# A change to a kernel

A Trainium2 kernel in Tile for eight cores. Each change is traced through the code before it is run; then its result is given, and at the end why.

## The inputs

From the reference program:

~~~python
D_MODEL = 1024
BATCH = 1
SEQ = 512
DEPTH = 1
HEAD_DIM = 64
RWKV_HEADS = 8
ATTN_HEADS = 8
RWKV_WIDTH = RWKV_HEADS * HEAD_DIM
ATTN_WIDTH = ATTN_HEADS * HEAD_DIM
D_MIX = RWKV_WIDTH + ATTN_WIDTH
DECAY_RANK = 64
ICLR_RANK = 64
MOBA_BLOCK = 256
MOBA_TOPK = 3
Q_CHUNK = 32
RMS_EPS = 1e-6
GN_EPS = 64e-5
NEG = -1e30
N_RWKV_COLS = 3 * RWKV_WIDTH + DECAY_RANK + ICLR_RANK
N_ATTN_COLS = 3 * ATTN_WIDTH
D_IN_PROJ = N_RWKV_COLS + N_ATTN_COLS + D_MIX
RWKV_SPLITS = (RWKV_WIDTH, 2 * RWKV_WIDTH, 3 * RWKV_WIDTH, 3 * RWKV_WIDTH + DECAY_RANK)
kernel_name = "hymba_rwkv7_moba_alibi_sandwich"
_drawn_inputs = setup_float32
def setup_float32(seed: int = 0) -> dict:
    key = jax.random.key(0)
    ks = jax.random.split(key, 16)
    L, D = DEPTH, D_MODEL
    nrm = jax.random.normal
    return {
        "x": nrm(ks[0], (BATCH, SEQ, D), jnp.float32),
        "g_pre": 1.0 + 0.05 * nrm(ks[1], (L, D), jnp.float32),
        "w_in": nrm(ks[2], (L, D, D_IN_PROJ), jnp.float32) * D ** -0.5,
        "tshift_mu": jax.random.uniform(ks[3], (L, N_RWKV_COLS), jnp.float32),
        "w0": jax.random.uniform(ks[4], (L, RWKV_WIDTH), jnp.float32, -6.0, 1.0),
        "w2": nrm(ks[5], (L, DECAY_RANK, RWKV_WIDTH), jnp.float32) * 0.5 * DECAY_RANK ** -0.5,
        "a0": 0.1 * nrm(ks[6], (L, RWKV_WIDTH), jnp.float32),
        "a2": nrm(ks[7], (L, ICLR_RANK, RWKV_WIDTH), jnp.float32) * 0.5 * ICLR_RANK ** -0.5,
        "k_k": 0.85 + 0.05 * nrm(ks[8], (L, RWKV_WIDTH), jnp.float32),
        "k_a": 1.0 + 0.05 * nrm(ks[9], (L, RWKV_WIDTH), jnp.float32),
        "r_k": 0.1 * nrm(ks[10], (L, RWKV_HEADS, HEAD_DIM), jnp.float32),
        "lnx_w": 1.0 + 0.05 * nrm(ks[11], (L, RWKV_WIDTH), jnp.float32),
        "lnx_b": 0.02 * nrm(ks[12], (L, RWKV_WIDTH), jnp.float32),
        "w_out": nrm(ks[13], (L, D_MIX, D), jnp.float32) * D_MIX ** -0.5,
        "g_post": 1.0 + 0.05 * nrm(ks[14], (L, D), jnp.float32),
    }
def setup_float32(seed=0):
    import zlib
    import numpy as np
    out = dict(_drawn_inputs(seed))
    spreads = {}
    factors = {'w2': 3.408, 'lnx_b': 4.393}
    for name, (base, spread) in spreads.items():
        noise = np.random.default_rng([zlib.crc32(name.encode()), seed]).standard_normal(out[name].shape)
        drawn = base * np.exp(spread * noise) if base else spread * noise
        out[name] = __import__('jax').numpy.asarray(drawn.astype(out[name].dtype))
    for name, factor in factors.items():
        out[name] = (out[name] * factor).astype(out[name].dtype)
    return out
def setup_inputs():
    return {k: jnp.asarray(v).astype(jnp.bfloat16) for k, v in setup_float32(0).items()}
~~~

## The kernel

This version passes the check below. Parts that the changes do not touch are left out, as marked.

~~~python
import numpy as np
import ml_dtypes
import concourse.bass as bass
from concourse import mybir
AX = ("core_a", "core_b", "hbm")
BF = mybir.dt.bfloat16
FH = mybir.dt.bfloat16
F32 = mybir.dt.float32
ACTF = mybir.ActivationFunctionType
ALU = mybir.AluOpType
T, D, HD, C = 512, 1024, 64, 64
DEC = float(np.exp(-0.5) / 2.0)
NEG = -1e30
RMS_EPS, GN_EPS = 1e-6, 64e-5
GROUPS = [list(range(8))]
# ... lines 16 to 27 left out
def _consts():
# ... lines 29 to 38 left out
    c["mD"] = up.T & same8
    c["mM"] = up.T & same64 & ~same8
    c["mS"] = up & same64
    c["mI"] = (p[:, None] <= p[None]) & same64
    c["neg"] = np.where(p[None] > p[:, None], NEG, 0.0)
    c["negT"] = np.where(p[:, None] > p[None], NEG, 0.0)
    c["II"] = np.vstack([np.eye(64)] * 2)
    tri = np.zeros((128, 2, 65))
    for b in range(2):
        tri[64 * b:64 * b + 64, b, 1:] = np.triu(np.ones((64, 64)))
    c["tri"] = tri.reshape(128, 130)
    c["mh"] = np.repeat((p[:, None] // 64 == np.arange(2)[None]).astype(float), 64, axis=1)
    names, offs, o = [], {}, 0
    for k, v in c.items():
        offs[k] = (o, v.shape[1])
        o += v.shape[1]
    return np.concatenate([np.asarray(v, dtype=np.float64) for v in c.values()], axis=1).astype(ml_dtypes.bfloat16), offs
def kernel(tc, ins, outs):
    nc = tc.nc
    x, win_d, wout_d, out = ins["x"], ins["w_in"], ins["w_out"], outs[0]
    carr, coff = _consts()
    cdram = nc.inline_tensor(carr, name="cst")
    s_ = np.arange(512)
    al = np.stack([np.stack([np.where(s_ >= 256, 256.0, 0.0), s_ % 256]) * 2.0 ** -(h + 1) for h in range(8)])
    idd = nc.inline_tensor(np.eye(128).astype(ml_dtypes.bfloat16), name="idd")
    alib = nc.inline_tensor(al.reshape(16, 512).astype(ml_dtypes.bfloat16), name="alib")
    rmp = nc.inline_tensor(np.tile(np.arange(65) - 64.0, 4)[None].astype(ml_dtypes.bfloat16), name="rmp")
    with nc.allow_low_precision(reason="bf16 factors"), tc.sbuf_pool(name="sb", bufs=1) as sb, tc.psum_pool(name="ps", bufs=1) as pp:
        def S(shape, dt=BF, name=None):
            return sb.tile(shape, dt, name=name)
        xt = [S([128, 1024], BF, f"xt{i}") for i in range(4)]
        id_t = S([128, 128], BF, "id_t")
        g8 = S([8, 128], BF, "g8")
        cst = S([128, carr.shape[1]], BF, "cst_sb")
        def cs(k, p0=0, p1=128):
            if k == "ident":
                return id_t[p0:p1, :]
            o, n = coff[k]
            return cst[p0:p1, o:o + n]
        def wsrc(base):
            return win_d[0, :, bass.ds(pid * 64 + base, 64)].rearrange("(kt p) c -> p kt c", p=128)
        L = nc.sync.dma_start
        for i in range(4):
            L(out=xt[i][:], in_=x[0, 128 * i:128 * i + 128, :])
        wwd = S([128, 8, 128], BF, "wwd")
        L(out=wwd[:], in_=win_d[0, :, 1536:1664].rearrange("(kt p) c -> p kt c", p=128))
        L(out=id_t[:], in_=idd[:, :])
        L(out=g8[:], in_=ins["g_pre"][0, :].rearrange("(k p) -> k p", p=128))
        pid = nc.sync.partition_id()
        mu = ins["tshift_mu"]
        pvA = S([4, 128], BF, "pvA")
        L(out=pvA[3:4, :], in_=mu[0:1, 1536:1664])
        for half in range(2):
            L(out=pvA[0:3, 64 * half:64 * half + 64], in_=mu[0, 0:1536].rearrange("(j c) -> j c", c=512)[:, bass.ds(pid * 64, 64)])
        wk = [S([128, 8, 64], BF, f"wk{g}") for g in range(3)]
        for g, base in enumerate([512, 0, 1024]):
            L(out=wk[g][:], in_=wsrc(base))
        w2a = S([65, 64], BF, "w2a")
        L(out=w2a[0:64, :], in_=ins["w2"][0, :, :])
        L(out=w2a[64:65, :], in_=ins["w0"][0:1, :])
        a2a = S([128, 64], BF, "a2a")
        L(out=a2a[64:128, :], in_=ins["a2"][0, :, :])
        pvB = S([6, 128], BF, "pvB")
        for row, s0 in enumerate([ins["k_k"][0:1, :], ins["a0"][0:1, :], ins["k_a"][0:1, :], ins["r_k"][0, 0:1, :], ins["lnx_w"][0:1, :], ins["lnx_b"][0:1, :]]):
            L(out=pvB[row:row + 1, 0:64], in_=s0)
        ramp = S([1, 260], BF, "ramp")
        L(out=ramp[:], in_=rmp[:, :])
        L(out=cst[:], in_=cdram[:, :])
        kat = S([66, 512], BF, "kat")
        qat = S([66, 512], BF, "qat")
        wq = S([128, 8, 320], BF, "wq")
        for n, base in enumerate([1664, 2176, 2688, 3200, 3712]):
            L(out=wq[:, :, 64 * n:64 * n + 64], in_=wsrc(base))
        L(out=kat[64:66, :], in_=alib[bass.ds(pid * 2, 2), :])
        xr = S([128, 2, 256], BF, "xr")
        gpB = S([128, 256], BF, "gpB")
        for q in range(4):
            qs, qc = slice(32 * q, 32 * q + 32), slice(256 * q, 256 * q + 256)
            L(out=xr[qs], in_=x[0, :, qc].rearrange("(h t) c -> t h c", h=2)[bass.ds(pid * 32, 32)])
            L(out=gpB[qs, :], in_=ins["g_post"][0:1, qc].broadcast_to([32, 256]))
        wo = S([128, 8, 1024], BF, "wo")
        L(out=wo[0:64], in_=wout_d[0, 0:512, :].rearrange("(h p) c -> p h c", p=64))
        L(out=wo[64:128], in_=wout_d[0, 512:1024, :].rearrange("(h p) c -> p h c", p=64))
        mm = nc.tensor.matmul
        act = nc.scalar.activation
        V, G, A_ = nc.vector, nc.gpsimd, nc.scalar
        ET = mybir.EngineType
# ... lines 126 to 132 stand in the diff
        ones = S([1, 64], BF, "ones")
        V.memset(ones[:], 1.0)
        mhalf = S([128, 4], F32, "mhalf")
        V.memset(mhalf[:], -0.5)
        V.memset(qat[64:66, :], 1.0)
        gne = S([128, 1], F32, "gne")
        G.memset(gne[:], GN_EPS)
        rme = S([128, 1], F32, "rme")
        G.memset(rme[:], 4 * RMS_EPS)
        def warm(n, name):
            wp = PS([128, 512], F32, name, "a")
            for _ in range(n):
                mm(wp[:], lhsT=zer[:, 0:128], rhs=zer[:], start=True, stop=True)
        gT = S([128, 8], F32, "gT")
        xT = [S([128, 514], BF, f"xT{kt}") for kt in range(8)]
        for kt in range(8):
            G.memset(xT[kt][:, 0:2], 0.0)
        ssa = [S([128, 1], F32, f"ssa{i}") for i in range(4)]
        ssv = [S([128, 1], F32, f"ssv{i}") for i in range(4)]
        rs = [S([128, 1], F32, f"rs{i}") for i in range(4)]
        sqj = [S([128, 512], BF, f"sqj{i}") for i in range(2)]
        xh = [S([128, 1024], BF, f"xh{i}") for i in range(4)]
        mc = S([128, 4], F32, "mc")
        mc1 = S([128, 4], F32, "mc1")
        pc = S([128, 6], F32, "pc")
        bd1s = S([128, 128], BF, "bd1s")
        pch = S([128, 6], F32, "pch")
        pch1 = S([128, 6], F32, "pch1")
        wdm = [S([128, 256], BF, f"wdm{h}") for h in range(2)]
        thw = [S([65, 256], BF, f"thw{h}") for h in range(2)]
        for h in range(2):
            G.memset(thw[h][64:65, :], 1.0)
        wdt = [S([128, 256], BF, f"wdt{h}") for h in range(2)]
        th = S([128, 4, 64], BF, "th")
        ta = S([128, 256], BF, "ta")
        Ep = S([128, 4, 65], BF, "Ep")
        En = S([128, 4, 65], BF, "En")
        sqk, kkn, bm, kmul, kb, kp, nb, Bt, Kt = (S([128, 256], BF, n) for n in ("sqk", "kkn", "bm", "kmul", "kb", "kp2", "nb", "Bt", "Kt"))
        n2c = S([128, 4], F32, "n2c")
        rin = S([128, 4], BF, "rin")
        Q = S([128, 2, 3, 128], BF, "Q")
        quadf = S([128, 128], F32, "quadf")
        v4 = lambda t: t[:].rearrange("p (a b c) -> p a b c", a=2, b=2)
        e4 = lambda t, o: t[:, :, o:o + 64].rearrange("p (a b) c -> p a b c", a=2)
        qv = Q[:].rearrange("p a q (b c) -> p a q b c", b=2)
        pt, pm = {}, {}
        def sumsq(i):
            act(sqj[0][:], xt[i][:, 0:512], ACTF.Square, scale=1.0 / 32.0, accum_out=ssa[i][:])
            V.scalar_tensor_tensor(sqj[1][:], xt[i][:, 512:1024], 1.0 / 1024.0, xt[i][:, 512:1024], ALU.mult, ALU.mult, accum_out=ssv[i][:])
            V.tensor_scalar(ssv[i][:], ssv[i][:], ssa[i][:], RMS_EPS, ALU.add, ALU.add)
            G.tensor_tensor(rs[i][:], ssv[i][:], mhalf[:, 0:1], ALU.pow)
        def tps(hf, kt):
            return (tp0, tp1)[hf][kt // 4][:, kt % 4]
        def norm(i):
            V.tensor_scalar(xh[i][:], xt[i][:], rs[i][:], None, ALU.mult)
            for kt in range(8):
                nc.tensor.transpose(tps(i // 2, kt)[:, 128 * (i % 2):128 * (i % 2) + 128], xh[i][:, 128 * kt:128 * kt + 128], ident)
        def evac(hf, kts, eng):
            for kt in kts:
                o = xT[kt][:, 2 + 256 * hf:258 + 256 * hf]
                if eng is V:
# ... lines 194 to 200 stand in the diff
                mm(wdp[:], lhsT=wwd[:, kt, :], rhs=xT[kt][:, 1 + 256 * h:258 + 256 * h], start=n == 0, stop=n == 7)
        def wd_mix(h):
            act(wdt[h][:], pt["wd", h][:, 1:257], ACTF.Copy, scale=col(mc1, 3))
            V.scalar_tensor_tensor(wdm[h][:], pt["wd", h][:, 0:256], col(mc, 3), wdt[h][:], ALU.mult, ALU.add)
            act(thw[h][0:64, :], wdm[h][0:64, :], ACTF.Tanh)
        def proj(g, name, ns=range(8)):
            if g not in pt:
                pt[g] = PS([128, 257], F32, name)
            for n in ns:
                for h in range(2):
                    mm(pt[g][H2[h], :], lhsT=wk[g][:, KT[n], :], rhs=xT[KT[n]][:, 1 + 256 * h:258 + 256 * h], start=n == 0, stop=n == 7)
        def mix_a(g, prm, name):
            pm[g] = S([128, 256], BF, name + "t"), S([128, 256], BF, name + "m")
            act(pm[g][0][:], pt[g][:, 1:257], ACTF.Copy, scale=col(mc1, prm))
        def mix_b(g, prm):
            V.scalar_tensor_tensor(pm[g][1][:], pt[g][:, 0:256], col(mc, prm), pm[g][0][:], ALU.mult, ALU.add)
            return pm[g][1]
        DT = [S([128, 2, 128], BF, f"DT{h}") for h in range(2)]
        Dm = [S([128, 2, 128], BF, f"Dm{h}") for h in range(2)]
        Mm = [S([128, 2, 128], BF, f"Mm{h}") for h in range(2)]
        YT = [S([128, 2, 128], BF, f"YT{h}") for h in range(2)]
        BM = [S([128, 2, 256], BF, f"BM{h}") for h in range(2)]
        LakT = [S([128, 2, 128], BF, f"LakT{h}") for h in range(2)]
# ... lines 224 to 235 stand in the diff
            norm(0)
            gT_p = PS([128, 8], BF, "gTp", "a")
            nc.tensor.transpose(gT_p[:], g8[:], cs("ident", 0, 8)[:, 0:8])
            warm(2, "warm1")
            sumsq(2)
            V.tensor_copy(gT[:], gT_p[:])
# ... lines 242 to 257 stand in the diff
                    G.tensor_copy(Q[:, i2, 2, 64 * j:64 * j + 64], cs("II"))
            G.tensor_copy(quadf[:], cs("quad"))
            wd_mm(0)
            wd_mix(0)
            wd_mm(1)
            wd_mix(1)
            pvU_p = PS([128, 6], BF, "pvUp", "a")
            proj(0, "kp")
            mix_a(0, 1, "kp")
            proj(1, "rp")
            mix_a(1, 0, "rp")
            nc.tensor.transpose(pvU_p[:], pvB[:], cs("ident", 0, 6)[:, 0:6])
            V.tensor_copy(pc[:], pvU_p[:])
# ... lines 271 to 283 stand in the diff
            V.tensor_scalar(kkn[:], km[:], col(pc, 0), None, ALU.mult)
            cu = PS([128, 260], F32, "cu")
            for h in range(2):
                mm(cu[H2[h], :], lhsT=ones[:], rhs=ramp[:], start=True, stop=False)
# ... lines 288 to 308 stand in the diff
            V.tensor_tensor(qv[:, :, 0], v4(kkn), e4(Ep, 0), ALU.mult)
            V.tensor_tensor(v4(Bt), v4(nb), e4(En, 1), ALU.mult)
# ... lines 311 to 318 stand in the diff
                    mm(P3[h][:, i2, :], lhsT=Q[H2[h], i2, 0, :], rhs=Bt[H2[h], cc], start=True, stop=True)
                    mm(P1[h][:, i2, :], lhsT=Bt[H2[h], cc], rhs=rq, start=True, stop=True)
            def gram2(h):
                P2.append(PS([128, 2, 256], F32, f"P2{h}"))
                for i2 in range(2):
                    cc = slice(128 * i2, 128 * i2 + 128)
                    rq = Q[H2[h], i2, 0:2, :].rearrange("p a b -> p (a b)")
                    mm(P2[h][:, i2, :], lhsT=Kt[H2[h], cc], rhs=rq, start=True, stop=True)
            gram(0)
            gram(1)
            for h in range(2):
                V.tensor_tensor(Dm[h][:], P3[h][:], mb("mD"), ALU.mult)
                V.tensor_tensor(DT[h][:], P1[h][:, :, 0:128], mb("mDT"), ALU.mult)
# ... lines 332 to 386 stand in the diff
            vcp = [PS([128, 2, 64], F32, f"vcp{h}") for h in range(2)]
            for h in range(2):
# ... lines 389 to 549 stand in the diff
            ysq = S([128, 256], BF, f"ysq{h}")
            yP = S([128, 256], BF, f"yP{h}")
            t1 = S([128, 256], BF, f"t1{h}")
            lnv = S([128, 256], F32, f"lnv{h}")
            rg = S([128, 256], BF, f"rg{h}")
            act(ysq[hp, :], yps[h][hp, :], ACTF.Square, scale=0.125)
            V.tensor_tensor(yP[hp, :], yps[h][hp, :], Pg[hp, :], ALU.mult)
            var = PS([128, 256], F32, f"var{h}", "r")
            mm(var[hp, :], lhsT=cs("bd1", 64 * h, 64 * h + 64)[:, hp], rhs=ysq[hp, :], start=True, stop=True)
            act(lnv[hp, :], var[hp, :], ACTF.Ln, bias=gne[hp, :])
            act(rg[hp, :], lnv[hp, :], ACTF.Exp, scale=-0.5)
            V.tensor_tensor(t1[hp, :], yP[hp, :], rg[hp, :], ALU.mult)
            V.tensor_tensor(ysh[h][0:64, :], t1[hp, :], Qg[hp, :], ALU.add)
        def exchange(h):
            yalls[h] = yall = S([128, 8, 32], BF, f"yall{h}")
            with tc.collective(replica_groups=GROUPS, shared_outs=[yall[:]], sems=1) as cc:
                (rv,) = cc.sems
                inc = cc.remote_dma_broadcast_einops(yall[:], ysh[h][:].rearrange("p (s f) -> p s f", s=8), remote_sem=rv, rearrange="R p S f -> S p R f")
                cc.wait_inc(rv, inc, acquire=[yall[:]])
        def tail(h):
            yall = yalls[h]
            op = PS([128, 256], F32, f"op{h}", "r")
            for j in range(8):
                for q in range(4):
                    mm(op[32 * q:32 * q + 32, :], lhsT=yall[:, j, :], rhs=wo[:, j, 256 * q:256 * q + 256], start=j == 0, stop=j == 7, tile_position=(0, 32 * q))
# ... lines 575 to 581 stand in the diff
            orr = S([128, 1], F32, f"orr{h}")
            act(orr[:], ol[:], ACTF.Exp, scale=-0.5)
            res = S([128, 256], F32, f"res{h}")
            V.scalar_tensor_tensor(res[:], op[:], orr[:], gpB[:], ALU.mult, ALU.mult)
            fin = S([128, 256], BF, f"fin{h}")
            V.tensor_tensor(fin[:], res[:], xr[:, h], ALU.add)
            fall = S([128, 8, 256], BF, f"fall{h}")
            with tc.collective(replica_groups=GROUPS, shared_outs=[fall[:]], sems=1) as cc:
                (rv,) = cc.sems
                inc = cc.remote_dma_broadcast_einops(fall[:], fin[:], remote_sem=rv, repeat="R p f -> S p R f")
                cc.wait_inc(rv, inc, acquire=[fall[:]])
            for q in range(4):
# ... lines 594 to 603 stand in the diff
        tail(1)
~~~

## The check

Each version is built for the chip and then run in the instruction-level simulator with its race detector on. The run must end, and the outputs must be finite and agree with the reference within bounds. A version can fail by a data race, a semaphore race, a deadlock, NaN or inf, wrong values, a read of memory that it has not written, or a refusal by the build. The simulator fills memory that was never written with NaN and refuses most reads of bytes that still belong to an earlier tile. Tile gives a tile its slot at its first write; tiles of one tag take their slots in the order in which the code first writes them, while other ready work may be reordered; a deadlock over slots is found when the kernel is built.

## Change 1, to the kernel above

~~~diff
--- before.py
+++ after.py
@@ -126,7 +126,7 @@
         col = lambda t, i: t[:, i:i + 1]
         H2 = (slice(0, 64), slice(64, 128))
         def PS(shape, dt=F32, name=None, tag="r"):
-            return pp.tile(shape, dt, name=name, tag=tag, bufs={"r": 3, "i": 3, "a": 2}[tag])
+            return pp.tile(shape, dt, name=name, tag=tag, bufs={"r": 6, "a": 2}[tag])
         ident = cs("ident")
         zer = S([128, 512], BF, "zer")
         V.memset(zer[:], 0.0)
@@ -194,7 +194,7 @@
                     V.tensor_scalar(o, tps(hf, kt), col(gT, kt), None, ALU.mult)
                 else:
                     act(o, tps(hf, kt), ACTF.Copy, scale=col(gT, kt))
-        KT = (0, 1, 3, 2, 5, 6, 4, 7)
+        KT = (0, 4, 1, 5, 2, 6, 3, 7)
         def wd_mm(h):
             pt["wd", h] = wdp = PS([128, 257], F32, f"wdp{h}")
             for n, kt in enumerate(KT):
@@ -224,12 +224,132 @@
         MrkT = [S([128, 2, 128], BF, f"MrkT{h}") for h in range(2)]
         rbu = [S([128, 2, 128], BF, f"rbu{h}") for h in range(2)]
         p3u = [S([128, 2, 128], BF, f"p3u{h}") for h in range(2)]
-        p2u = [S([128, 2, 256], BF, f"p2u{h}") for h in range(2)]
+        p2u = [S([128, 2, 128], BF, f"p2u{h}") for h in range(2)]
+        p2v = [S([128, 2, 128], BF, f"p2v{h}") for h in range(2)]
         def mb(k):
             return cs(k).unsqueeze(1).broadcast_to([128, 2, 128])
+        done, todo, post = set(), [], []
+        live = [0]
+        def gap(us):
+            while todo:
+                cost, need, new, fn = todo[0]
+                if cost > us + 0.04 or not need <= done or (new and live[0] >= 2):
+                    return
+                todo.pop(0)
+                live[0] += new
+                us -= cost
+                fn()
+        def flush(dve, act_):
+            left = {"v": dve, "a": act_, "g": 9.0}
+            for it in list(post):
+                eng, cost, need, tag, free, fn = it
+                if cost > left[eng] + 0.04 or not need <= done:
+                    left[eng] = -1.0
+                    continue
+                post.remove(it)
+                left[eng] -= cost
+                fn()
+                live[0] -= free
+                if tag:
+                    done.add(tag)
+        PG = {}
+        def alloc(name, shape, dt=F32):
+            PG[name] = PS(shape, dt, name, "a")
+        vo = S([128, 4, 65], BF, "vo")
+        nm = S([128, 4], BF, "nm")
+        pT = [S([128, 512], BF, f"pT{j}") for j in range(4)]
+        gt = {g: (S([128, 256], BF, g + "t"), S([128, 256], BF, g + "g")) for g in ("gr", "ga")}
+        gr, ga = gt["gr"][1], gt["ga"][1]
+        Pg, Qg, rk, bonv, ql = (S([128, 256], BF, n) for n in ("Pg", "Qg", "rk", "bonv", "ql"))
+        orc = S([128, 4], F32, "orc")
+        on = S([128, 4, 64], BF, "on")
+        ysh = [S([128, 256], BF, f"ysh{h}") for h in range(2)]
+        E = frozenset
+        def T(cost, fn, need=(), new=0):
+            todo.append((cost, E(need), new, fn))
+        def P(eng, cost, fn, need=(), tag=None, free=0):
+            post.append((eng, cost, E(need), tag, free, fn))
+        def q_mm(kt):
+            if kt == 0:
+                alloc("qkp", [128, 512])
+            mm(PG["qkp"][:], lhsT=wq[:, kt, 0:128], rhs=xT[kt][:, 2:514], start=kt == 0, stop=kt == 7)
+            if kt == 7:
+                P("a", .48, lambda: act(qat[0:64, :], PG["qkp"][0:64, :], ACTF.Copy, scale=0.125))
+                P("a", .48, lambda: act(kat[0:64, :], PG["qkp"][64:128, :], ACTF.Copy), tag="kat", free=1)
+        def v_mm(i, j):
+            if i == 0 and j == 0:
+                alloc("vap", [128, 4, 64])
+            for kt in range(4 * j, 4 * j + 4):
+                mm(PG["vap"][:, i, :], lhsT=xT[kt][:, 2 + 128 * i:130 + 128 * i], rhs=wq[:, kt, 128:192], start=kt == 0, stop=kt == 7)
+            if i == 3 and j == 1:
+                P("a", .26, lambda: act(vo[:, :, 0:64], PG["vap"][:], ACTF.Copy), tag="vo", free=1)
+        def g_mm(g, o, kt):
+            if kt == 0:
+                alloc(g, [128, 256])
+            for h in range(2):
+                mm(PG[g][H2[h], :], lhsT=wq[:, kt, o:o + 64], rhs=xT[kt][:, 2 + 256 * h:258 + 256 * h], start=kt == 0, stop=kt == 7)
+            if kt == 7:
+                P("a", .26, lambda: act(gt[g][0][:], PG[g][:], ACTF.Tanh, scale=0.5), tag=g + "t")
+                P("v", .34, lambda: V.scalar_tensor_tensor(gt[g][1][:], gt[g][0][:], 1.0, PG[g][:], ALU.add, ALU.mult), need=(g + "t",), tag=g, free=1)
+                if g == "gr":
+                    P("g", .6, lambda: G.tensor_scalar(Pg[:], gr[:], col(pc, 4), None, ALU.mult), need=("gr",), tag="Pg")
+        def lp_mm(i):
+            alloc(f"lp{i}", [128, 512])
+            lp, n = PG[f"lp{i}"], 128 * i + 128
+            mm(lp[:, 0:n], lhsT=qat[:, 128 * i:128 * i + 128], rhs=kat[:, 0:n], start=True, stop=False)
+            mm(lp[:, 128 * i:n], lhsT=ident, rhs=cs("neg"), start=False, stop=True)
+            P("v", (.2, .33, .47, .6)[i], lambda: V.tensor_reduce(nm[:, i:i + 1], lp[:, 0:n], mybir.AxisListType.X, ALU.max, negate=True), tag=f"nm{i}", free=1)
+        def lt_a(j):
+            alloc(f"lt{j}", [128, 512])
+            lp, o = PG[f"lt{j}"], 128 * j
+            mm(lp[:, o:512], lhsT=kat[:, o:o + 128], rhs=qat[:, o:512], start=True, stop=False)
+        def lt_b(j):
+            lp, o = PG[f"lt{j}"], 128 * j
+            mm(lp[:, o:o + 128], lhsT=ident, rhs=cs("negT"), start=False, stop=False)
+            for i in range(j, 4):
+                mm(lp[:, 128 * i:128 * i + 128], lhsT=nm[:, i:i + 1].broadcast_to([128, 128]), rhs=ident, start=False, stop=i == 3)
+            P("a", (.48, .37, .26, .16)[j], lambda: act(pT[j][:, o:512], lp[:, o:512], ACTF.Exp), tag=f"pT{j}", free=1)
+        def bon_mm():
+            alloc("bon", [128, 256])
+            mm(PG["bon"][:], lhsT=bd1s[:], rhs=rk[:], start=True, stop=True)
+            P("v", .34, lambda: V.tensor_tensor(bonv[:], PG["bon"][:], vm[:], ALU.mult), tag="bonv", free=1)
+            P("g", .6, lambda: G.tensor_scalar(ql[:], bonv[:], col(pc, 5), None, ALU.add), need=("bonv",), tag="ql")
+            P("g", .6, lambda: G.tensor_tensor(Qg[:], ql[:], gr[:], ALU.mult), need=("ql", "gr"), tag="Qg")
+        def ov_mm(i):
+            if i == 0:
+                alloc("ov", [128, 4, 65])
+            for j in range(i + 1):
+                mm(PG["ov"][:, i, :], lhsT=pT[j][:, 128 * i:128 * i + 128], rhs=vo[:, j], start=j == 0, stop=j == i)
+            if i == 3:
+                P("v", .09, lambda: V.reciprocal(orc[:], PG["ov"][:, :, 64]), tag="orc")
+                P("v", .34, lambda: V.tensor_tensor(on[:], PG["ov"][:, :, 0:64], orc[:].unsqueeze(2).broadcast_to([128, 4, 64]), ALU.mult), need=("orc",), tag="on", free=1)
+        def on_mm():
+            alloc("onT", [128, 2, 128], BF)
+            for i in range(4):
+                nc.tensor.transpose(PG["onT"][H2[i // 2], i % 2, :], on[:, i, :], ident)
+            for h in range(2):
+                P("v", .2, lambda h=h: V.tensor_tensor(ysh[h][64:128, :], PG["onT"][H2[h]].rearrange("p a b -> p (a b)"), ga[H2[h], :], ALU.mult), need=("ga",), tag=f"at{h}", free=h)
+        for kt in range(8):
+            T(.22, lambda kt=kt: q_mm(kt), new=kt == 0)
+        for i in range(4):
+            for j in range(2):
+                T(.13, lambda i=i, j=j: v_mm(i, j), new=i == 0 and j == 0)
+        for kt in range(8):
+            T(.13, lambda kt=kt: g_mm("gr", 192, kt), new=kt == 0)
+        for kt in range(8):
+            T(.13, lambda kt=kt: g_mm("ga", 256, kt), new=kt == 0)
+        for i in (3, 2, 1, 0):
+            T(.07 * i + .15, lambda i=i: lp_mm(i), need=("kat",), new=1)
+        for j in range(4):
+            T(.22 - .05 * j, lambda j=j: lt_a(j), need=("kat",), new=1)
+            T(.28 - .06 * j, lambda j=j: lt_b(j), need=("nm0", "nm1", "nm2", "nm3"))
+        T(.13, bon_mm, need=("rk", "vm"), new=1)
+        for i in range(4):
+            T(.05 * i + .05, lambda i=i: ov_mm(i), need=("vo", "pT0", "pT1", "pT2", "pT3"), new=i == 0)
+        T(.25, on_mm, need=("on",), new=1)
         with tc.manual_schedule(engines={ET.PE, ET.Activation, ET.DVE, ET.Pool}):
             warm(11, "warm0")
-            tp0 = [PS([128, 4, 256], BF, f"tp0{q}", "i") for q in range(2)]
+            tp0 = [PS([128, 4, 256], BF, f"tp0{q}", "r") for q in range(2)]
             tp1 = [PS([128, 4, 256], BF, f"tp1{q}", "r") for q in range(2)]
             sumsq(0)
             sumsq(1)
@@ -242,16 +362,16 @@
             norm(1)
             warm(2, "warm2")
             sumsq(3)
-            evac(0, (0, 2, 4, 6, 7), A_)
+            evac(0, (0, 1, 2, 3), A_)
             norm(2)
             norm(3)
             pvT_p = PS([128, 4], BF, "pvTp", "a")
             nc.tensor.transpose(pvT_p[:], pvA[:], cs("ident", 0, 4)[:, 0:4])
-            evac(0, (1, 3, 5), V)
-            evac(1, (0, 2, 4), A_)
+            evac(0, (4, 5, 6, 7), V)
+            evac(1, (0, 1, 2, 3), A_)
             V.tensor_copy(mc[:], pvT_p[:])
             V.tensor_scalar(mc1[:], mc[:], -1.0, 1.0, ALU.mult, ALU.add)
-            evac(1, (1, 3, 5, 6, 7), V)
+            evac(1, (4, 5, 6, 7), V)
             G.tensor_copy(pvB[:, 64:128], pvB[:, 0:64])
             for i2 in range(2):
                 for j in range(2):
@@ -271,13 +391,14 @@
             V.tensor_scalar(pch[:], pc[:], 0.5, None, ALU.mult)
             G.tensor_scalar(bd1s[:], cs("bd1"), col(pc, 3), None, ALU.mult)
             V.tensor_scalar(pch1[:], pc[:], -0.5, 1.0, ALU.mult, ALU.add)
-            zp = PS([128, 4, 64], F32, "zp", "i")
+            zp = PS([128, 4, 64], F32, "zp")
             for i in range(4):
                 mm(zp[:, i, :], lhsT=thw[i // 2][:, 128 * (i % 2):128 * (i % 2) + 128], rhs=w2a[:], start=True, stop=True)
             act(th[:], zp[:], ACTF.Tanh, scale=0.5)
-            ap_ = PS([128, 256], F32, "ap", "a")
+            ap_ = PS([128, 256], F32, "ap")
             for h in range(2):
                 mm(ap_[H2[h], :], lhsT=a2a[64:128, :], rhs=wdm[h][64:128, :], start=True, stop=True)
+            gap(.44)
             km = mix_b(0, 1)
             act(sqk[:], km[:], ACTF.Square, scale=col(pc, 0))
             act(ta[:], ap_[:], ACTF.Tanh, scale=0.5, bias=col(pch, 1))
@@ -288,21 +409,24 @@
             for i2 in range(2):
                 for h in range(2):
                     mm(cu[H2[h], 130 * i2:130 * i2 + 130], lhsT=th[:, 2 * h + i2, :], rhs=cs("tri"), start=False, stop=i2 == 1)
+            gap(.44)
             act(Ep[:], cu[:].rearrange("p (b c) -> p b c", c=65), ACTF.Exp, scale=-DEC)
             act(En[:], cu[:].rearrange("p (b c) -> p b c", c=65), ACTF.Exp, scale=DEC)
             rm = mix_b(1, 0)
-            n2 = PS([128, 2, 2], F32, "n2", "i")
+            n2 = PS([128, 2, 2], F32, "n2")
             for i2 in range(2):
                 mm(n2[:, i2, :], lhsT=sqk[:, 128 * i2:128 * i2 + 128], rhs=cs("mh2"), start=True, stop=True)
             V.tensor_scalar(n2c[:], n2[:].rearrange("p a b -> p (a b)"), 1e-24, None, ALU.max)
             V.reciprocal(rin[:], n2c[:])
             proj(2, "vp", range(4))
-            rnb = PS([128, 256], F32, "rnb", "i")
+            rnb = PS([128, 256], F32, "rnb")
             for i2 in range(2):
                 for h in range(2):
                     mm(rnb[H2[h], 128 * i2:128 * i2 + 128], lhsT=rin[:, 2 * i2 + h:2 * i2 + h + 1].broadcast_to([128, 64]), rhs=ident, start=True, stop=True)
             proj(2, "vp", range(4, 8))
+            gap(.88)
             mix_a(2, 2, "vp")
+            flush(0, 1.0)
             V.tensor_scalar(bm[:], ta[:], -0.5, -0.5, ALU.mult, ALU.add)
             V.tensor_tensor(kb[:], kkn[:], bm[:], ALU.mult)
             V.tensor_tensor(nb[:], kb[:], rnb[:], ALU.mult)
@@ -311,8 +435,8 @@
             V.tensor_tensor(qv[:, :, 1], v4(rm), e4(Ep, 1), ALU.mult)
             P1, P2, P3 = [], [], []
             def gram(h):
-                P1.append(PS([128, 2, 256], F32, f"P1{h}", "ri"[h]))
-                P3.append(PS([128, 2, 128], F32, f"P3{h}", "ri"[h]))
+                P1.append(PS([128, 2, 256], F32, f"P1{h}"))
+                P3.append(PS([128, 2, 128], F32, f"P3{h}"))
                 for i2 in range(2):
                     cc = slice(128 * i2, 128 * i2 + 128)
                     rq = Q[H2[h], i2, 0:2, :].rearrange("p a b -> p (a b)")
@@ -332,55 +456,41 @@
                 act(p3u[h][:], P3[h][:], ACTF.Copy)
                 act(rbu[h][:], P1[h][:, :, 128:256], ACTF.Copy)
                 G.tensor_tensor(YT[h][:], DT[h][:], ident.unsqueeze(1).broadcast_to([128, 2, 128]), ALU.add)
-            def gate_mm(o, name):
-                p = PS([128, 256], F32, name, "a")
-                for kt in range(8):
-                    for h in range(2):
-                        mm(p[H2[h], :], lhsT=wq[:, kt, o:o + 64], rhs=xT[kt][:, 2 + 256 * h:258 + 256 * h], start=kt == 0, stop=kt == 7)
-                return p, S([128, 256], BF, name + "t"), S([128, 256], BF, name + "g")
-            def gate_tanh(g):
-                act(g[1][:], g[0][:], ACTF.Tanh, scale=0.5)
-            def gate_mul(g):
-                V.scalar_tensor_tensor(g[2][:], g[1][:], 1.0, g[0][:], ALU.add, ALU.mult)
-                return g[2]
+            gap(.85)
+            V.tensor_scalar(kmul[:], ta[:], col(pch, 2), col(pch1, 2), ALU.mult, ALU.add)
+            V.tensor_tensor(kp[:], km[:], kmul[:], ALU.mult)
             def prod_mm(name, lhsT, rhs, plus=None):
-                p = PS([128, 2, 2, 128], F32, f"{name}p", "i")
+                ps = []
                 for h in range(2):
+                    p = PS([128, 2, 128], F32, f"{name}p{h}")
+                    ps.append(p)
                     for i2 in range(2):
                         if plus is not None:
-                            mm(p[:, h, i2, :], lhsT=ident, rhs=plus[h][:, i2], start=True, stop=False)
-                        mm(p[:, h, i2, :], lhsT=lhsT[h][:, i2], rhs=rhs[h][:, i2], start=plus is None, stop=True)
-                return p
-            def prod(name, lhsT, rhs, plus=None):
-                p = prod_mm(name, lhsT, rhs, plus)
-                o = [S([128, 2, 128], BF, f"{name}{h}") for h in range(2)]
-                V.tensor_copy(o[0][:], p[:, 0])
-                act(o[1][:], p[:, 1], ACTF.Copy)
-                return o
-            grg = gate_mm(192, "grp")
+                            mm(p[:, i2, :], lhsT=ident, rhs=plus[h][:, i2], start=True, stop=False)
+                        mm(p[:, i2, :], lhsT=lhsT[h][:, i2], rhs=rhs[h][:, i2], start=plus is None, stop=True)
+                return ps, [S([128, 2, 128], BF, f"{name}{h}") for h in range(2)]
+            def evac2(po):
+                V.tensor_copy(po[1][0][:], po[0][0][:])
+                act(po[1][1][:], po[0][1][:], ACTF.Copy)
+                return po[1]
+            prod = lambda *a_, **k_: evac2(prod_mm(*a_, **k_))
             D2 = prod("D2", DT, Dm)
             D2T = prod("D2T", Dm, DT)
-            V.tensor_scalar(kmul[:], ta[:], col(pch, 2), col(pch1, 2), ALU.mult, ALU.add)
-            V.tensor_tensor(kp[:], km[:], kmul[:], ALU.mult)
             V.tensor_tensor(v4(Kt), v4(kp), e4(En, 1), ALU.mult)
             for h in range(2):
                 G.tensor_tensor(Mm[h][:], p3u[h][:], mb("mM"), ALU.mult)
+            gap(.4)
             AT = prod("AT", D2, YT, plus=YT)
             D4 = prod("D4", D2T, D2)
             gram2(0)
             gram2(1)
+            gap(.15)
             vm = mix_b(2, 2)
-            gate_tanh(grg)
-            for h in range(2):
-                act(p2u[h][:], P2[h][:], ACTF.Copy)
-                G.tensor_tensor(LakT[h][:], p2u[h][:, :, 0:128], mb("mS"), ALU.mult)
-            gag = gate_mm(256, "gap")
+            done.add("vm")
+            for h in range(2):
+                act(p2u[h][:], P2[h][:, :, 0:128], ACTF.Copy)
+                G.tensor_tensor(LakT[h][:], p2u[h][:], mb("mS"), ALU.mult)
             XdT = prod("XdT", D4, AT, plus=AT)
-            gr = gate_mul(grg)
-            for h in range(2):
-                G.tensor_tensor(BM[h][:, :, 0:128], rbu[h][:], mb("mI"), ALU.mult)
-                G.tensor_tensor(MrkT[h][:], p2u[h][:, :, 128:256], mb("mI"), ALU.mult)
-            gate_tanh(gag)
             Z = [S([128, 2, 128], BF, f"Z{h}") for h in range(2)]
             Kb = [S([128, 2, 128], BF, f"Kb{h}") for h in range(2)]
             Vc = [S([128, 2, 64], BF, f"Vc{h}") for h in range(2)]
@@ -389,161 +499,100 @@
                 for i2 in range(2):
                     mm(vcp[h][:, i2, :], lhsT=vm[H2[h], 128 * i2:128 * i2 + 128], rhs=cs("cmat", 64 * h, 64 * h + 64), start=True, stop=True)
                 act(Vc[h][:], vcp[h][:], ACTF.Copy)
-            mhb = cs("mh").rearrange("p (a b) -> p a b", a=2)
-            tA = [PS([128, 3, 128], BF, f"tA{i2}", "r") for i2 in range(2)]
+            V.tensor_tensor(rk[:], rm[:], kp[:], ALU.mult)
+            done.add("rk")
+            for h in range(2):
+                act(p2v[h][:], P2[h][:, :, 128:256], ACTF.Copy)
+            for h in range(2):
+                G.tensor_tensor(BM[h][:, :, 0:128], rbu[h][:], mb("mI"), ALU.mult)
+                G.tensor_tensor(MrkT[h][:], p2v[h][:], mb("mI"), ALU.mult)
+            gap(.25)
+            N1 = prod("N1", XdT, Mm)
+            N1T = prod("N1T", Mm, XdT)
+            flush(.35, .3)
+            tA = PS([128, 2, 3, 128], BF, "tA")
             for i2 in range(2):
                 cc = slice(128 * i2, 128 * i2 + 128)
-                nc.tensor.transpose(tA[i2][:, 0, :], Q[:, i2, 0, :], ident)
-                nc.tensor.transpose(tA[i2][:, 1, :], Bt[:, cc], ident)
-                nc.tensor.transpose(tA[i2][:, 2, :], Kt[:, cc], ident)
-            for i2 in range(2):
-                for h in range(2):
-                    V.tensor_copy(Z[h][:, i2, 0:64], tA[i2][:, 0, H2[h]])
-            N1 = prod("N1", XdT, Mm)
-            N1T = prod("N1T", Mm, XdT)
-            ga = gate_mul(gag)
-            lv = PS([128, 2, 2, 64], F32, "lv", "i")
+                nc.tensor.transpose(tA[:, i2, 0, :], Q[:, i2, 0, :], ident)
+                nc.tensor.transpose(tA[:, i2, 1, :], Bt[:, cc], ident)
+                nc.tensor.transpose(tA[:, i2, 2, :], Kt[:, cc], ident)
+            for h in range(2):
+                V.tensor_copy(Z[h][:, :, 0:64], tA[:, :, 0, H2[h]])
+            lv = PS([128, 2, 2, 64], F32, "lv")
             for h in range(2):
                 for i2 in range(2):
                     mm(lv[:, h, i2, :], lhsT=LakT[h][:, i2], rhs=Vc[h][:, i2], start=True, stop=True)
                 act(Z[h][:, :, 64:128], lv[:, h], ACTF.Copy)
-            qkp = PS([128, 512], F32, "qkp", "a")
-            for kt in range(8):
-                mm(qkp[:], lhsT=wq[:, kt, 0:128], rhs=xT[kt][:, 2:514], start=kt == 0, stop=kt == 7)
+            gap(.2)
             N2 = prod("N2", N1T, N1)
             N2T = prod("N2T", N1, N1T)
-            act(qat[0:64, :], qkp[0:64, :], ACTF.Copy, scale=0.125)
-            V.tensor_copy(kat[0:64, :], qkp[64:128, :])
             B0 = prod("B0", XdT, Z)
-            vap = PS([128, 4, 64], F32, "vap", "a")
-            def vap_mm(i):
-                for kt in range(8):
-                    mm(vap[:, i, :], lhsT=xT[kt][:, 2 + 128 * i:130 + 128 * i], rhs=wq[:, kt, 128:192], start=kt == 0, stop=kt == 7)
-            nm = S([128, 4], BF, "nm")
-            lps = {}
-            def lp_mm(i):
-                lps[i] = lp = PS([128, 512], F32, f"lp{i}", "a")
-                n = 128 * i + 128
-                mm(lp[:, 0:n], lhsT=qat[:, 128 * i:128 * i + 128], rhs=kat[:, 0:n], start=True, stop=False)
-                mm(lp[:, 128 * i:n], lhsT=ident, rhs=cs("neg"), start=False, stop=True)
-            def lp_max(i):
-                V.tensor_reduce(nm[:, i:i + 1], lps[i][:, 0:128 * i + 128], mybir.AxisListType.X, ALU.max, negate=True)
-            pT = [S([128, 512], BF, f"pT{j}") for j in range(4)]
-            lts = {}
-            def lt_mm(j):
-                o = 128 * j
-                lts[j] = lp = PS([128, 512], F32, f"lt{j}", "a")
-                mm(lp[:, o:512], lhsT=kat[:, o:o + 128], rhs=qat[:, o:512], start=True, stop=False)
-                mm(lp[:, o:o + 128], lhsT=ident, rhs=cs("negT"), start=False, stop=False)
-                for i in range(j, 4):
-                    mm(lp[:, 128 * i:128 * i + 128], lhsT=nm[:, i:i + 1].broadcast_to([128, 128]), rhs=ident, start=False, stop=i == 3)
-            def lt_exp(j):
-                act(pT[j][:, 128 * j:512], lts[j][:, 128 * j:512], ACTF.Exp)
-            for i in range(4):
-                vap_mm(i)
-            for i2 in range(2):
-                for h in range(2):
-                    V.tensor_tensor(BM[h][:, i2, 128:256].rearrange("p (g c) -> p g c", g=2), tA[i2][:, 1, H2[h]].unsqueeze(1).broadcast_to([128, 2, 64]), mhb, ALU.mult)
+            flush(.35, .3)
+            gap(.45)
+            mhb = cs("mh").rearrange("p (a b) -> p a b", a=2).unsqueeze(1).broadcast_to([128, 2, 2, 64])
+            def spread(o, k, h):
+                V.tensor_tensor(o.rearrange("p i (g c) -> p i g c", g=2), tA[:, :, k, H2[h]].unsqueeze(2).broadcast_to([128, 2, 2, 64]), mhb, ALU.mult)
+            N4T = prod("N4T", N2, N2T)
             B1 = prod("B1", N1T, B0, plus=B0)
-            N4T = prod("N4T", N2, N2T)
-            vo = S([128, 4, 65], BF, "vo")
-            G.memset(vo[:, :, 64:65], 1.0)
-            act(vo[:, :, 0:64], vap[:], ACTF.Copy)
-            lp_mm(3)
-            lp_mm(2)
+            flush(.5, .4)
+            gap(.4)
             B2 = prod("B2", N2T, B1, plus=B1)
-            lp_max(3)
+            for h in range(2):
+                spread(BM[h][:, :, 128:256], 1, h)
+            flush(.35, .4)
+            gap(.4)
+            yps = [PS([128, 256], F32, f"yp{h}") for h in range(2)]
+            for h in range(2):
+                mm(yps[h][H2[h], :], lhsT=zer[:, 0:64], rhs=zer[:, 0:256], start=True, stop=False)
             XZ = prod("XZ", N4T, B2, plus=B2)
-            for i2 in range(2):
-                for h in range(2):
-                    V.tensor_tensor(Kb[h][:, i2].rearrange("p (g c) -> p g c", g=2), tA[i2][:, 2, H2[h]].unsqueeze(1).broadcast_to([128, 2, 64]), mhb, ALU.mult)
+            for h in range(2):
+                spread(Kb[h][:], 2, h)
             WC = S([64, 8], F32, "WC")
             wcs = float(np.exp(-DEC * 64))
             for h in range(2):
                 V.tensor_scalar(WC[:, 4 * h:4 * h + 4], Ep[H2[h], :, 64], wcs, None, ALU.mult)
-            ysh = [S([128, 256], BF, f"ysh{h}") for h in range(2)]
+            flush(.0, .4)
+            gap(.3)
             GR = [S([64, 2, 256], BF, f"GR{h}") for h in range(2)]
             HW = [S([64, 4, 64], F32, f"HW{h}") for h in range(2)]
-            hps = PS([64, 8, 64], F32, "hp")
             gps = [PS([64, 2, 256], F32, f"gr{h}") for h in range(2)]
-            for h in range(2):
-                for c in range(4):
-                    i2, hh = c // 2, c % 2
-                    mm(hps[:, 4 * h + c, :], lhsT=Kb[h][:, i2, 64 * hh:64 * hh + 64], rhs=Vc[h][:, i2], start=True, stop=False)
-                    mm(hps[:, 4 * h + c, :], lhsT=BM[h][:, i2, 128 + 64 * hh:192 + 64 * hh], rhs=XZ[h][:, i2, 64:128], start=False, stop=True)
-                for i2 in range(2):
-                    mm(gps[h][:, i2, :], lhsT=cs("ident")[:, H2[h]], rhs=Q[:, i2, 1:3, :].rearrange("p a b -> p (a b)"), start=True, stop=False)
-                    mm(gps[h][:, i2, :], lhsT=XZ[h][:, i2, 0:64], rhs=BM[h][:, i2, :], start=False, stop=True)
-                act(GR[h][:], gps[h][:], ACTF.Copy)
-                V.tensor_tensor(HW[h][:], hps[:, 4 * h:4 * h + 4], WC[:, 4 * h:4 * h + 4].unsqueeze(2).broadcast_to([64, 4, 64]), ALU.mult)
-                if h == 0:
-                    ST = [S([64, 64], BF, f"ST{c}") for c in range(8)]
-                    V.tensor_copy(ST[1][:], HW[0][:, 0, :])
-            nc.scalar.preload_act_table_set("natural_log_exp_and_others")
-            yps = [PS([128, 256], F32, f"yp{h}", "i") for h in range(2)]
+            hps = [PS([64, 4, 64], F32, f"hp{h}") for h in range(2)]
+            ST = [S([64, 64], BF, f"ST{c}") for c in range(8)]
             def y_init(h):
-                mm(yps[h][H2[h], :], lhsT=zer[:, 0:64], rhs=zer[:, 0:256], start=True, stop=False)
                 for i2 in range(2):
                     o = yps[h][H2[h], 128 * i2:128 * i2 + 128]
                     mm(o, lhsT=XZ[h][:, i2, 64:128], rhs=BM[h][:, i2, 0:128], start=False, stop=False)
                     mm(o, lhsT=Vc[h][:, i2], rhs=MrkT[h][:, i2], start=False, stop=False)
-            Pg = S([128, 256], BF, "Pg")
-            Qg = S([128, 256], BF, "Qg")
-            rk = S([128, 256], BF, "rk")
-            bonv = S([128, 256], BF, "bonv")
-            orc = S([128, 4], F32, "orc")
-            on = S([128, 4, 64], BF, "on")
-            att = {}
-            def fill(c):
-                if c == 1:
-                    y_init(0)
-                    lp_max(2)
-                    lp_mm(1)
-                    lp_mm(0)
-                if c == 2:
-                    lp_max(1)
-                    lp_max(0)
-                    V.tensor_tensor(rk[:], rm[:], kp[:], ALU.mult)
-                    V.tensor_scalar(Pg[:], gr[:], col(pc, 4), None, ALU.mult)
-                if c == 3:
-                    lt_mm(0)
-                    lt_mm(1)
-                    lt_exp(0)
-                    lt_exp(1)
-                    y_init(1)
-                if c == 4:
-                    lt_mm(2)
-                    lt_exp(2)
-                    lt_mm(3)
-                    lt_exp(3)
-                if c == 5:
-                    bon = PS([128, 256], F32, "bon", "a")
-                    mm(bon[:], lhsT=bd1s[:], rhs=rk[:], start=True, stop=True)
-                    V.tensor_tensor(bonv[:], bon[:], vm[:], ALU.mult)
-                    V.scalar_tensor_tensor(Qg[:], bonv[:], col(pc, 5), gr[:], ALU.add, ALU.mult)
-                    att["ov"] = ov = PS([128, 4, 65], F32, "ov", "a")
-                    for i in range(4):
-                        for j in range(i + 1):
-                            mm(ov[:, i, :], lhsT=pT[j][:, 128 * i:128 * i + 128], rhs=vo[:, j], start=j == 0, stop=j == i)
-                if c == 6:
-                    ov = att["ov"]
-                    V.reciprocal(orc[:], ov[:, :, 64])
-                    V.tensor_tensor(on[:], ov[:, :, 0:64], orc[:].unsqueeze(2).broadcast_to([128, 4, 64]), ALU.mult)
-                    att["onT"] = onT = PS([128, 2, 128], BF, "onT", "a")
+            for h in range(2):
+                for i2 in range(2):
+                    mm(gps[h][:, i2, :], lhsT=cs("ident")[:, H2[h]], rhs=Q[:, i2, 1:3, :].rearrange("p a b -> p (a b)"), start=True, stop=False)
+                    mm(gps[h][:, i2, :], lhsT=XZ[h][:, i2, 0:64], rhs=BM[h][:, i2, :], start=False, stop=True)
+                for c in range(4):
+                    i2, hh = c // 2, c % 2
+                    mm(hps[h][:, c, :], lhsT=Kb[h][:, i2, 64 * hh:64 * hh + 64], rhs=Vc[h][:, i2], start=True, stop=False)
+                    mm(hps[h][:, c, :], lhsT=BM[h][:, i2, 128 + 64 * hh:192 + 64 * hh], rhs=XZ[h][:, i2, 64:128], start=False, stop=True)
+                act(GR[h][:], gps[h][:], ACTF.Copy)
+                V.tensor_tensor(HW[h][:], hps[h][:], WC[:, 4 * h:4 * h + 4].unsqueeze(2).broadcast_to([64, 4, 64]), ALU.mult)
+                if h == 0:
+                    V.tensor_copy(ST[1][:], HW[0][:, 0, :])
+            y_init(0)
             for c in range(1, 8):
                 h, i2, hh = c // 4, (c % 4) // 2, c % 2
                 if c < 7:
-                    sp = PS([64, 64], F32, f"sp{c}", "r")
+                    sp = PS([64, 64], F32, f"sp{c}")
                     mm(sp[:], lhsT=GR[h][:, i2, 128 + 64 * hh:192 + 64 * hh], rhs=ST[c][:], start=True, stop=True)
                     V.scalar_tensor_tensor(ST[c + 1][:], sp[:], WC[:, c:c + 1], HW[h][:, c % 4, :], ALU.mult, ALU.add)
-                fill(c)
                 mm(yps[h][H2[h], 128 * i2 + 64 * hh:128 * i2 + 64 * hh + 64], lhsT=ST[c][:], rhs=GR[h][:, i2, 64 * hh:64 * hh + 64], start=False, stop=c % 4 == 3)
-            onT = att["onT"]
-            for i in range(4):
-                nc.tensor.transpose(onT[H2[i // 2], i % 2, :], on[:, i, :], ident)
-            ONT = onT[:].rearrange("p a b -> p (a b)")
-        def att_gate(h):
-            V.tensor_tensor(ysh[h][64:128, :], ONT[H2[h], :], ga[H2[h], :], ALU.mult)
+                if c == 3:
+                    y_init(1)
+                flush(.35, .5)
+                gap(.3)
+            while todo or post:
+                n = 4 * len(todo) + len(post)
+                flush(9, 9)
+                gap(9)
+                assert 4 * len(todo) + len(post) < n
+            nc.scalar.preload_act_table_set("natural_log_exp_and_others")
         yalls = {}
         def gn(h):
             hp = H2[h]
@@ -575,7 +624,7 @@
             oss = S([128, 1], F32, f"oss{h}")
             osj = S([128, 256], BF, f"osj{h}")
             act(osj[:], op[:], ACTF.Square, accum_out=oss[:])
-            tot = PS([128, 1], F32, f"tot{h}", "i")
+            tot = PS([128, 1], F32, f"tot{h}")
             mm(tot[:], lhsT=quadf[:], rhs=oss[:], start=True, stop=True)
             ol = S([128, 1], F32, f"ol{h}")
             act(ol[:], tot[:], ACTF.Ln, bias=rme[:])
@@ -594,10 +643,8 @@
                 nc.sync.dma_start(
                     out=out[0, 256 * h:256 * h + 256, 256 * q:256 * q + 256].rearrange("(r t) c -> t r c", t=32),
                     in_=fall[32 * q:32 * q + 32])
-        att_gate(0)
         gn(0)
         exchange(0)
-        att_gate(1)
         gn(1)
         exchange(1)
         tail(0)
~~~

### Trace

1. Hunks in order.
   - PS: tags "r" 3, "i" 3, "a" 2 become "r" 6, "a" 2, so eight banks still.
   - KT and the evac lists are reordered; `xT` is touched.
   - p2u is halved and p2v is new.
   - A work queue is added: `todo`, `post`, `gap`, `flush`, `live`. The attention and gate tiles (`vo`, `nm`, `pT`, `gt`, `Pg`, `Qg`, `on`, `ysh`) are declared early and their matmuls become closures on tag "a".
   - tp0, zp, n2, rnb, P1/P3, tot go to "r"; ap_ goes from "a" to "r".
   - prod is split into two banks, one per head. tA becomes one tile and hps two. yps is written earlier, with its zero matmul.
   - The old gate, vap, lp, lt, fill and att_gate code is removed, with its memset.

2. Do the "r" tiles fit in six slots in code order?
   - tp0 and tp1 take 4, and wdp0 and wdp1 make 6. The evacs that release tp are issued before kp and rp are written.
   - Later kp, rp, zp, ap_ make 4. When rnb is written the holders are vp, n2, rnb, at most cu with them.
   - gram: vp + P10, P30, P11, P31 = 5. Their readers (Dm, DT, p3u, rbu) are issued before D2p0 and D2p1.
   - P20, P21 with vp is 3 plus earlier prods already evacuated. XdT then gives P2×2 + 2 = 4, and vcp likewise.
   - tA + yps×2 + XZ×2 = 5. The `spread(Kb...)` reads then end tA.
   - yps×2 + gps×2 + hps×2 = 6. sp1 follows `act(GR[h][:]...)` and the HW product, so slots are free again.
   The release of each seventh tile is issued earlier, so no slot cycle appears.

3. Can the "a" tiles deadlock? warm, gTp, pvTp and pvUp precede the first `gap(.44)`. From there a task with `new` starts only if `live[0] < 2`, and `live[0] -= free` runs after `fn()` of the last reader. Checks on readers:
   - qkp is freed by the kat copy, which is second on ACT.
   - "gr" is freed by the V product, which needs "grt".
   - onT has free=0 for at0 and free=1 for at1.
   At most two are open and every release precedes the third write.

4. Does the drain loop end? The assertion is `4 * len(todo) + len(post) < n`. One popped task removes 4 and adds at most 3 (g_mm "gr" adds 3, bon_mm adds 3). A blocked head, such as lp_mm(3) waiting on "kat", is opened by `flush(9, 9)`, whose ACT budget covers .48 + .48. "rk" and "vm" are added to `done` in the printed code. The assertion holds.

5. PSUM accumulation bits. The Trainium skill's PSUM page says a `first_mm` clears bits over the whole bank on the quadrants written, without touching data.
   - v_mm runs i=0 j=0, j=1, then i=1: each column group finishes before the next start, and other queue work goes to other banks.
   - g_mm interleaves h=0 and h=1 but on partitions 0–63 and 64–127, which are different quadrants.
   - prod_mm with `plus`: i2=0 starts and ends before i2=1 starts.
   - yps: one zero matmul with start=True over 256 columns, then only start=False, so every later write adds. The first y_init follows XZ, which is evacuated by then.
   Sums are kept.

6. Sizes of new PSUM tiles: tA is 2·3·128·2 = 1536 B, gps 2·256·4 = 2048 B, hps 4·64·4 = 1024 B, lp 512·4 = 2048 B. Each fits a 2 KiB bank. Pool's new operations read gr, pc, bonv, ql, p2u, p2v, rbu and the masks in `cst`, all in SBUF, so the rule that GpSimd has no PSUM access is respected.

7. Names bound before use: the closures use vm, km-derived kp, and rm at call time. bon_mm needs ("rk", "vm"), and both are set after `vm = mix_b(2, 2)` and the rk product. `pT[j]`, `on`, `orc` and `ysh` exist before the queue. `need=("ga",)` on at0/at1 gives ga a writer first. Bound in time.

8. Who writes the new early tiles?
   - nm: lp_mm's V reduce, columns 0 to 3. lt_b needs all four tags.
   - kat rows 0–63: ACT copy; rows 64–65: DMA from alib. qat rows 64–65: `V.memset(qat[64:66, :], 1.0)`.
   - pT[j]: columns 128j to 511 by Exp. ov_mm(i) reads block i ≥ j only.
   - p2v: ACT copies before MrkT.
   - ysh rows 64–127: at0/at1; rows 0–63: gn.
   These all have writers.

9. vo is [128, 4, 65], 520 B per partition. Its writes in the new code: `act(vo[:, :, 0:64], PG["vap"][:], ACTF.Copy)`, which covers columns 0 to 63 of each of the four blocks. Its read: `rhs=vo[:, j]`, all 65 columns, in ov_mm. Is column 64 written elsewhere? The old version had `G.memset(vo[:, :, 64:65], 1.0)` just before its Copy into vo. That line is removed in the diff, along with `vo = S(...)`. The new declaration `vo = S([128, 4, 65], BF, "vo")` is followed at once by `nm = S(...)`, with no memset. The early constants are ones, mhalf, qat, gne, rme, xT edges, thw row 64 and zer; vo is not among them.

10. Could a left-out line supply it? The spans left out inside the scheduled body are marked as standing in the diff, and the printed pieces around them (236–241, 258–270, 284–287, 309–310, 319–331, 387–388) do not name vo. Lines 16–27 and 29–38 precede the kernel function, where this tile does not exist. So column 64, four bf16 elements per partition, has no writer.

11. First trip: ov_mm(0) with i=0, j=0 reads vo[:, 0], including element 64, never written. A middle trip, i=2, reads blocks 0 to 2; the last, i=3, reads blocks 0 to 3. All touch the missing column. Its result would feed `V.reciprocal(orc[:], PG["ov"][:, :, 64])`, the softmax denominator, then `on`, ysh and every output. The tag "vo" guards only the Copy, so no schedule avoids the read.

12. Remaining places. gn and tail are unchanged but for tot on "r", where op, var and tot are at most a few tiles. The table preload now follows the drain loop, after the last Exp and Tanh. The merged Z copy and spread carry one more dimension: `[128, 2, 2, 64]` on both sides, matching shapes, with one PSUM tensor input each. No second fault was found.

13. Weighing: slots, queue progress and accumulation close on printed lines. The missing ones column is certain on every schedule. It should be met first as a matmul reading SBUF bytes that nothing wrote; NaN in the denominator would be only the later consequence. The forecast is a read of unwritten memory.

Verdict before the run: it reads memory that it has not written, or goes out of bounds (chance of passing: 3 in 100).

### Result

The version read memory that it had not written, or went out of bounds.

~~~text
concourse.bass_interp.WorkerFailure: Worker process crashed during simulation: 1 (exit code 1), 2 (exit code 1), 3 (exit code 1), 4 (exit code 1), 5 (exit code 1), 6 (exit code 1), 7 (exit code 1), 8 (exit code 1)
Worker 1 raised RuntimeError: Attempt to read data for sbuf tensor vo_263 (id: 111) accessed memory that's partially uninitialized
(The other workers' errors are in this exception's `raised`, and on stderr.)
~~~

## Trying a fix

Step 9 found this fault: the message's vo_263 is the tile `vo`, which lost `G.memset(vo[:, :, 64:65], 1.0)` while `ov_mm` still reads 65 columns. Only column 64 of each block lacks a writer, hence "partially uninitialized"; the repair restores ones beside the new declaration, before every read.

~~~diff
--- before.py
+++ after.py
@@ -257,4 +257,5 @@
             PG[name] = PS(shape, dt, name, "a")
         vo = S([128, 4, 65], BF, "vo")
+        G.memset(vo[:, :, 64:65], 1.0)
         nm = S([128, 4], BF, "nm")
         pT = [S([128, 512], BF, f"pT{j}") for j in range(4)]
~~~

The memset writes column 64 of all four blocks and the Copy writes columns 0 to 63, so `vo[:, j]` is whole before `ov_mm` and the softmax sums are right. No tile is added. The remaining risk is a second fault that the crash hid, in the six "r" slots, the queue's order or the drain assertion; the build already passed those that concern slots and the queue, so a pass is likely. Chance of passing: 88 in 100.

The patched version passed the check.

The run confirms that restoring column 64 of `vo` cures the fault, and the check found no second one behind it. It ran in the simulator, not on a chip. The added line orders nothing more than the reads of `vo`, and gives up no part of the change. The "remaining risk" in the forecast is too narrow: races and wrong values outside the queue's order were also still open.

## Why change 1 failed

The deciding rule is the checker's: a plain matmul may not read SBUF that was never written, and it reads every column that its operand names. Before the change a constant column written next to the Copy protected the read.

The tag "vo" in `done` cannot stand in for it, since it only orders the Copy before the matmul. A chip would be harmed too (not run): by the code, leftover SBUF contents would enter the softmax denominator and scale every attention output.

The trace in hindsight. The forecast was right. Step 9 decided it, by comparing the columns written with the 65 read, and step 11 followed it to `ov_mm(0)`.

Step 2 is false in "When rnb is written the holders are vp, n2, rnb, at most cu with them": rnb's matmul reads `rin`, which is computed after `V.tensor_scalar(n2c[:], ...)` has read n2, so n2 is finished by then, while nothing in the printed code makes rnb wait for the ACT reads of ap_ and cu. By code order kp, rp, zp, ap_, cu, n2 are the six tiles after wdp1, and vp can then take kp's slot, since `km = mix_b(0, 1)` precedes it. The slots still suffice.

Step 7 is false in naming kp and rm among the closures' names: no closure uses them, since `V.tensor_tensor(rk[:], rm[:], kp[:], ALU.mult)` stands in line. The closures do use vm, and the guard on it holds.

Step 10 holds: the spans marked as standing in the diff are printed there, and lines 16–27 and 29–38 precede `kernel`.

Step 12 is false in two details. The preload does not follow the last Exp, since `gn` and `tail` still call `ACTF.Exp` after it. The shape `[128, 2, 2, 64]` is that of `spread` alone; the merged Z copy is `[128, 2, 64]` on both sides. Neither changes the result.

To carry over. When a tile's declaration or its writes are moved or rewritten, list every partial write of the old code, such as a memset of one constant column, and check that the new code's writes still cover every element that a later instruction reads.
